# A change to a kernel

A Trainium2 kernel in Tile. Each change is traced through the code before it is run; then its result is given, and at the end why.

## The inputs

From the reference program:

~~~python
D_MODEL = 1024
BATCH = 1
SEQ = 512
DEPTH = 2
HEAD_DIM = 64
ROPE_DIMS = HEAD_DIM // 4
ROPE_THETA = 500000.0
Q_BLOCK = 128
CONV_W = 3
CONV_WIDTH = 512
DIFF_HEADS = 4
DIFF_V_DIM = 2 * HEAD_DIM
NSA_HEADS = 8
NSA_GROUPS = 2
NSA_HPG = NSA_HEADS // NSA_GROUPS
CMP_BLOCK = 32
CMP_STRIDE = 16
SEL_BLOCK = 64
SEL_TOPK = 16
N_LOCAL_SEL = 2
WINDOW = 512
PHI_HIDDEN = 128
BRANCH_WIDTH = 512
N_BRANCHES = 3
D_FF = 2816
ALPHA = (2 * DEPTH) ** 0.25
BETA = (8 * DEPTH) ** -0.25
LN_EPS = 1e-5
NEG = -1e30
BIG = 1e30
COL_SIZES = (CONV_WIDTH, CONV_WIDTH, CONV_WIDTH,
             DIFF_HEADS * 2 * HEAD_DIM, DIFF_HEADS * 2 * HEAD_DIM, DIFF_HEADS * DIFF_V_DIM,
             NSA_HEADS * HEAD_DIM, 6 * NSA_GROUPS * HEAD_DIM, N_BRANCHES * NSA_HEADS,
             N_BRANCHES * D_MODEL)
D_IN = sum(COL_SIZES)
SPLIT_POINTS = tuple(int(c) for c in np.cumsum(COL_SIZES)[:-1])
GRID_W = 64
CTX_LEN = 256
EPS = 1e-6
NEG_2 = -1e30
FOURIER_WIDTH = D_MODEL // 2
NA_KH = 8
def setup_inputs(seed=0):
    out = dict(first_inputs(seed))
    for name, value in second_inputs(seed + 1).items():
        if name != "x":
            out[name + "_2"] = value
    return out
def setup_inputs(seed=0):
    import zlib
    import numpy as np
    out = dict(_drawn_inputs(seed))
    spreads = {}
    factors = {'diff_lambda': 6.265,
     'diff_subln': 8.0,
     'nsa_cmp_pos': 7.435,
     'ffn_conv_b': 5.475,
     'ada_b_2': 2.976,
     'norm1_g_2': 8.0,
     'norm2_g_2': 6.324,
     'ev_q_norm_2': 8.0,
     'ev_k_norm_2': 8.0,
     'ev_sink_2': 8.0,
     'od_q_norm_2': 8.0,
     'od_k_norm_2': 8.0,
     'od_rel_bias_2': 25.041}
    for name, (base, spread) in spreads.items():
        noise = np.random.default_rng([zlib.crc32(name.encode()), seed]).standard_normal(out[name].shape)
        drawn = base * np.exp(spread * noise) if base else spread * noise
        out[name] = __import__('jax').numpy.asarray(drawn.astype(out[name].dtype))
    for name, factor in factors.items():
        out[name] = (out[name] * factor).astype(out[name].dtype)
    return out
~~~

## The kernel

This version passes the check below. Parts that the changes do not touch are left out, as marked.

~~~python
import math
from contextlib import ExitStack
import numpy as np
import concourse.bass as bass
import concourse.tile as tile
from concourse import mybir
F32 = mybir.dt.float32
F32R = mybir.dt.float32r
BF = mybir.dt.bfloat16
AF = mybir.ActivationFunctionType
OP = mybir.AluOpType
AX = mybir.AxisListType
D = 1024
SEQ = 512
NT = SEQ // 128
KT = D // 128
DEPTH = 2
# ... lines 18 to 21 left out
BIG = 3e38
FF = 2816
FFT = FF // 128
PARTS = ((0, 10), (10, 22))
PARTSX = ((0, 8), (8, 16), (16, 22))
PARTSC = ((0, 6), (6, 12), (12, 18), (18, 22))
WRAW = 4
# ... lines 29 to 43 stand in the diff
def raw(ap):
    return ap.bitcast(F32)
class Gen:
    def __init__(self, ctx, tc, t):
        self.nc, self.tc, self.t = tc.nc, tc, t
        p = lambda n, b, **k: ctx.enter_context(tc.tile_pool(name=n, bufs=b, **k))
        self.cp = p("consts", 1)
        self.wp = p("wraw", WRAW)
        self.hp = p("wsplit", WSPLIT)
        self.pp = p("psum", 4, space=bass.MemoryType.PSUM)
        self.dp = p("scratch", 1, space=bass.MemoryType.DRAM)
        self.fq, self.budget, self.todo = [], 0.0, None
        self.bg, self.credit, self.rate = None, 0.0, 0.0
        nc = self.nc
        self.ident = self.const("ident")
        self.mhalf = self.cp.tile([128, 1], F32, name="mhalf", tag="mhalf")
# ... lines 60 to 71 stand in the diff
        return self.tile("R", name, [128, 512], F32R)[:, :n]
    def half(self, new, name, n):
        if name in self.pending:
            return self.pending.pop(name)[:, 256:256 + n]
        self.pending[name] = s = new(name)
        return s[:, :n]
    def FH(self, name, n=256):
        return self.half(self.F, name, n)
    def RH(self, name, n=256):
        return self.half(self.R, name, n)
    def small(self, name, shape, dt=F32, bufs=3):
        return self.ph.tile(list(shape), dt, name=name, tag=name, bufs=bufs)
    def P(self, tag="A", name="ps"):
        return self.pp.tile([128, 512], F32, name=name, tag=tag)
    def const(self, name, dt=F32, pool=None):
        src = self.t["c_" + name]
        pool = pool or self.cp
        if dt is F32:
            b = pool.tile(list(src.shape), F32, name=name, tag=name)
            self.load(b, src)
            return b
        if name not in ("ident",):
            b = pool.tile(list(src.shape), F32, name=name, tag=name)
            self.load(b, src)
        else:
            b = self.ident
        o = pool.tile(list(src.shape), dt, name=name + "n", tag=name + "n")
        self.nc.vector.tensor_copy(o, b)
        return o
    def load(self, dst, src):
        return self.nc.sync.dma_start(dst, src)
    def later(self, gen):
        self.fq.append(gen)
    def fill(self, us):
        self.budget = min(self.budget + us, us)
        while self.budget > 0 and self.fq:
            try:
                self.budget -= next(self.fq[0])
            except StopIteration:
                self.fq.pop(0)
    def drain(self, gen=None):
        if gen is not None:
            for _ in gen:
                pass
# ... lines 116 to 121 stand in the diff
        r = self.wp.tile([128, 1024], F32, name="wr", tag="wr")[:, :n]
        self.load(r, src)
        if held:
            c = shape[2]
            h, l = ([self.R("w" + a, c) for _ in range(shape[1])] for a in "hl")
            for k in range(shape[1]):
# ... lines 128 to 130 left out
        h = self.hp.tile([128, 1024], F32R, name="wh", tag="wh")[:, :n]
        l = self.hp.tile([128, 1024], F32R, name="wl", tag="wl")[:, :n]
        nc.scalar.copy(h, r)
        nc.vector.tensor_sub(l, r, raw(h))
        if self.bg is not None:
            self.credit += self.rate
            while self.credit >= 1.0:
                self.credit -= 1.0
                next(self.bg, None)
        return tuple(a.rearrange("p (a b) -> p a b", b=shape[2]) for a in (h, l))
    def split(self, src, hi, lo, scale=None):
# ... lines 142 to 148 left out
    def split_r(self, src, name, scale=None):
        n = src.shape[-1]
        if n == 512:
            a, b = self.R(name + "h"), self.R(name + "l")
        else:
            t = self.R(name)
            a, b = t[:, :n], t[:, 256:256 + n]
        self.split(src, a, b, scale=scale)
        return a, b
    def mm3(self, out, lh, ll, rh, rl, start, stop):
        mm = self.nc.tensor.matmul
        mm(out, lh, rh, start=start, stop=False)
        mm(out, lh, rl, start=False, stop=False)
        mm(out, ll, rh, start=False, stop=stop)
    def gemm_a(self, src, op, kt, n=SEQ, tag="G"):
        h, l = self.weight(src, (128, kt, 128))
        ps = self.P(tag)[:, :n]
# ... lines 166 to 170 left out
    def gemms_a(self, srcs, op, n=SEQ, tag="G"):
        kt, hd = KT, HEAD
        ws = [self.weight(src, (128, kt, 128)) for src in srcs[:hd]]
        ps = [self.P(tag)[:, :n] for _ in range(hd)]
        for a in range(2):
            ts = slice(a * n // 2, (a + 1) * n // 2)
# ... lines 177 to 181 left out
        for src in srcs[hd:]:
            yield self.get(self.gemm_a(src, op, kt, n))
    def gemm_b(self, srcs, cols, op, nt, done, outer=1, tag="G", head=0, there=None):
        kt = sum(n for _, n in srcs)
        ps = [self.P(tag)[:, :cols] for _ in range(nt)]
        k0, held = 0, []
        def step(i, k, h, l):
            xh, xl = op(k)
            ts = slice(i * 128, i * 128 + 128)
# ... lines 191 to 201 left out
        for c, (src, n) in enumerate(srcs):
# ... lines 203 to 220 left out
    def pairs(self, w, toks, done, whole=False, tag="G"):
        nb = len(toks) // 2
        ps = [self.P(tag) for _ in range(nb)]
        ws = []
        for c in range(2):
# ... lines 226 to 230 left out
            for j, k in ([(j, k) for j in js for k in ks] if whole else [(j, k) for k in ks for j in js]):
                (s, i), (h, l) = toks[j], ws[k // 4]
                ts = slice(i * 128, i * 128 + 128)
# ... lines 234 to 244 left out
    def transposed(self, xn, st, i, perm=False, ab=None):
        nc = self.nc
        for hf in range(2):
# ... lines 248 to 267 left out
            else:
                ts = slice(i * 128, i * 128 + 128)
# ... lines 270 to 272 left out
        for hf in range(2):
# ... lines 274 to 277 left out
        e.tensor_scalar(out, src, scale, eps, op0=OP.mult, op1=OP.add)
        e.tensor_tensor(out, out, self.mhalf.to_broadcast(list(out.shape)), op=OP.pow)
# ... lines 280 to 296 left out
        for hf in range(2):
# ... lines 298 to 318 left out
    def heads_t(self, z, c, ident=None):
        ps = self.P()
        for i in range(len(z)):
            self.nc.tensor.transpose(ps[:, i * 128:i * 128 + 128], z[i][:, c:c + 128], ident or self.ident)
        return ps[:, :len(z) * 128]
    def stack(self, ps, e, key, scale=None):
# ... lines 325 to 328 left out
        new = self.R if n > 256 else self.RH
        def hi(dst):
            if scale is None:
                nc.scalar.copy(dst, ps[own])
            else:
                nc.scalar.activation(dst, ps[own], AF.Copy, scale=scale[own])
        def lo(dst, h):
            if scale is None:
                nc.vector.tensor_sub(dst, ps[own], raw(h))
            else:
                nc.vector.scalar_tensor_tensor(dst, ps[own], scale[own], raw(h), op0=OP.mult, op1=OP.subtract)
        a = new("stk", n)
        hi(a[lower])
        if not key:
            lo(a[upper], a[lower])
            return a
        hi(a[upper])
        b = self.low(n)
        lo(b[lower], a[lower])
# ... lines 348 to 354 stand in the diff
        self.turn[n] += 1
        return self.lows[n][(self.turn[n] - 1) % self.bufs["L"]]
    def scores(self, out, q, k, ks, stop=True):
        mm = self.nc.tensor.matmul
        mm(out, q, k[0][:, ks], start=True, stop=False)
        mm(out, q, k[1][:, ks], start=False, stop=stop)
    def new_e(self):
        a, b, c = self.F("ea"), self.F("eb"), self.FH("ec")
        return [a[:, 0:128], c, a[:, 128:512], b]
    def causal_exp(self, qa, k, sums, fill):
        nc = self.nc
        es = self.new_e()
        for i in (3, 2, 1, 0):
            n = 128 * (i + 1)
            ps = self.P()
            self.scores(ps[:, :n], qa[:, i * 128:i * 128 + 128], k, slice(0, n), False)
            nc.tensor.matmul(ps[:, n - 128:n], self.identb, self.cmask, start=False, stop=True)
            nm = self.small("nmax", [128, 1], bufs=6)
# ... lines 373 to 377 left out
    def causal_pt(self, es, fill):
        nc = self.nc
        hl, where = [], {}
        for b, blocks in enumerate(self.PB):
# ... lines 382 to 393 left out
    def fold(self, y, po, odd, view=None):
        nc = self.nc
        own, oth = (slice(0, 64), slice(64, 128))[::-1 if odd else 1]
        v = view or (lambda a: a)
        nc.scalar.copy(y[own], v(po[oth]))
        nc.vector.tensor_add(y[own], y[own], v(po[own]))
    def over_sums(self, y, rc, ident, view=None):
        n = rc.shape[1]
        rb = self.F("rb") if n == NT else self.FH("rb")
        self.nc.gpsimd.tensor_copy(rb.rearrange("p (a d) -> p a d", d=64),
                                   rc.rearrange("p i e -> p (i e)")[:, :, None].to_broadcast([128, 2 * n, 64]))
        ps = self.P()[:, :n * 128]
        for i in range(n):
            self.nc.tensor.transpose(ps[:, i * 128:i * 128 + 128], rb[:, i * 128:i * 128 + 128], ident)
        v = view or (lambda a: a)
        self.nc.vector.tensor_mul(y, y, v(ps))
    def scale_rows(self, e, f):
        self.nc.vector.tensor_scalar(e, e, f, None, op0=OP.mult)
    def mixer1(self, l, xs, xin, xout, first):
# ... lines 413 to 425 left out
        zc, vst = [None] * NT, [None] * NT
        zq = [None] * NT
# ... lines 428 to 448 left out
        ya, yb, yc = [], [], []
# ... lines 450 to 467 left out
        def branch(b, ys, first=False, last=False):
            if b == 0:
                ys = [self.split_r(y, "ya") for y in ys]
            for j in range(KT):
                if j % 2 == 0:
                    wh, wl = self.weight(t["w_branch"][l, b, j // 2], (128, 4, 256))
# ... lines 474 to 490 left out
        self.drain(diff_proj(0, zd, vd))
# ... lines 492 to 505 left out
        for h in range(4):
# ... lines 507 to 555 left out
            self.drain()
# ... lines 557 to 572 left out
                w = self.wp.tile([128, 1024], F32, name="wr", tag="wr")
# ... lines 574 to 586 left out
        ps = self.P()
        nc.tensor.matmul(ps[:, 0:64], w2[:, 0].rearrange("p a d -> p (a d)"), hid[0], start=True, stop=True)
        kc = self.small("kc", [128, 2, 2, 32], F32R, bufs=1)
# ... lines 590 to 647 left out
            def s1(h, m):
                kk = (ks, kw)[m]
                sums = self.small("nsum", [128, NT])
                es = self.causal_exp(qs[h], kk, sums, NF[0])
                nc.vector.reciprocal(sums, sums)
                nc.vector.tensor_mul(sums, sums, ga[:, :, g * 4 + h, 1 + m])
                return es, sums
            def s2(es, rc):
                for i in range(NT):
                    self.scale_rows(es[i], rc[:, i:i + 1])
                return self.causal_pt(es, NF[1])
# ... lines 659 to 684 left out
        self.drain()
        self.drain(branch(2, yc, last=True))
# ... lines 687 to 695 left out
        for hf in range(2):
# ... lines 697 to 704 left out
            self.drain(self.gemm_b([(t["w_o"][l, hf, c], 2) for c in range(4)], 512, lambda k: mg[k], NT, dn,
                                   outer=OUTER if hf else 1, tag="G" if hf else "A"))
        self.after_all()
    def ffn1(self, l, xin, parts, whole, mid=None):
# ... lines 709 to 720 left out
        for p, (f0, f1) in enumerate(parts):
# ... lines 722 to 725 left out
            for f in range(f0, f1):
                c2 = []
# ... lines 728 to 746 left out
            for hf in range(2):
# ... lines 748 to 758 left out
                if end and hf:
                    self.drain(self.bg)
                    self.bg = None
                self.drain(self.gemm_b([(t["ffn_w_down"][l, hf, f0 // 2 + c], 2) for c in range(nk // 2)], 512,
# ... lines 763 to 765 left out
    def ada(self, l):
        nc, t = self.nc, self.t
        cb = []
# ... lines 769 to 777 left out
        for m in range(48):
            w = self.small("adaw", [128, D], bufs=2)
            self.load(w, t["ada_w_2"][l, m])
            for s in range(2):
# ... lines 782 to 784 left out
                nc.vector.scalar_tensor_tensor(j, w, 1.0, cb[s], op0=OP.mult, op1=OP.mult,
                                               accum_out=acc[s][:, m:m + 1])
# ... lines 787 to 811 left out
        for hf in range(2):
# ... lines 813 to 819 left out
        self.nc.scalar.activation(j, x, AF.Square, scale=1 / 32, accum_out=ss[:, hf:hf + 1])
# ... lines 821 to 838 left out
    def normed(self, z, ps, n, scale=1.0, then=None, pool=False):
# ... lines 840 to 856 left out
    def after_all(self, then=None):
        f, self.todo = self.todo, then
        if f is not None:
            f()
    def rope2(self, z, i, nh, tab):
# ... lines 862 to 866 left out
        for b in range(2):
            for a in range(2):
                e.tensor_mul(t5[:, :, a, b], z5[:, :, a, 1 - b], s5[:, None, a, b].to_broadcast([128, nh, 16]))
        z3 = z.rearrange("p (h d) -> p h d", d=64)
        e.tensor_mul(z3, z3, tab[:, i, 0:1, :].to_broadcast([128, nh, 64]))
# ... lines 872 to 890 stand in the diff
                nc.tensor.transpose(ps[:, o * 128:o * 128 + 128], es[i][0][:, a * 128:a * 128 + 128], ident)
# ... lines 892 to 905 stand in the diff
        u = [[None] * nt for _ in range(2)]
        ux = [[self.xp.tile([128, nt, 512], F32R, name="xu", tag="X", bufs=4) for _ in range(2)]
              for _ in range(2)] if nt == NT else None
        for i in range(nt):
            for gp in range(2):
                ps = self.P("G")
                ts = slice(i * 128, i * 128 + 128)
                for g in range(2):
                    h, l = ff[gp * 2 + g]
                    self.mm3(ps[:, g * 256:g * 256 + 256], h[:, ts], l[:, ts], self.dftc[0], self.dftc[1], True, True)
# ... lines 916 to 918 left out
                else:
                    u[gp][i] = self.split_r(ps, "u")
                yield 2.0
        if not ux:
            ps = [self.P("G")[:, :n] for _ in range(4)]
            for cs in range(2):
                wh, wl = self.weight(dft[cs], (128, nt, n))
# ... lines 926 to 933 left out
        ps = [self.P("G") for _ in range(4)]
        hn, hk = n // 2, nt // 2
        for par in range(2):
            wh, wl = self.weight(dft[par], (128, 2 * hk, hn))
# ... lines 938 to 955 left out
    def gated(self, srcs, op, nt, x, hf, g, tag, outer, after):
        nc = self.nc
        def dn(i, ps):
            if x[i][hf] is None:
                x[i][hf] = self.F("x")
                self.load(x[i][hf], self.xd[i, :, hf])
            self.gate_add(x[i][hf], ps, g[hf])
            if after is not None:
                after(i, hf)
        yield from self.gemm_b(srcs, 512, op, nt, dn, outer=outer, tag=tag)
        if after is not None:
            self.after_all()
# ... lines 968 to 978 left out
    def swiglu(self, l, st, x, g, after, parts):
        nc, t = self.nc, self.t
        op = lambda k: (st.op(0, k), st.op(1, k))
        ctx = st.nt < NT
        for p, (f0, f1) in enumerate(parts):
# ... lines 984 to 996 left out
            last = p == len(parts) - 1
# ... lines 998 to 1022 left out
    def sinks(self):
        sink = self.small("sink", [128, 2, 8], bufs=1)
# ... lines 1025 to 1027 left out
    def even_q(self, st, tabs, zq):
        def done(i, ps):
            zq[i] = self.F("zq")
            self.normed(zq[i], ps, 8, 0.125, tabs and (lambda: self.rope2(zq[i], i, 8, tabs[0])))
# ... lines 1032 to 1035 left out
    def even_kv(self, sc, sx, tab):
        zk, vst = [], []
        def done(b, ps):
            z = self.FH("zk")
            p3 = ps.rearrange("p (a c) -> p a c", a=2)
            def then():
                for a in range(2):
                    self.rope2(z[:, a * 128:a * 128 + 128], b * 2 - 2 + a, 2, tab)
            self.normed(z, p3[:, :, 0:128], 4, 1.0, then if b else None)
            zk.extend((z[:, :128], z[:, 128:]))
            for a in range(2):
                v = self.RH("vst").rearrange("p (g a) -> p g a", g=2)
                self.split(p3[:, a, 128:256].rearrange("p (g d) -> p g d", g=2), v[:, :, 0:64], v[:, :, 64:128])
                vst.append(v)
        self.drain(self.pairs(self.t["ev_w_in_kv_2"], [(sc, i) for i in range(2)] + [(sx, i) for i in range(NT)],
# ... lines 1051 to 1068 left out
    def sink_sum(self, out, nm, sums, sink, h, n):
        nc = self.nc
        sk = self.small("wsk", [128, NT])[:, :n]
        nc.scalar.activation(sk, nm, AF.Exp, bias=sink[:, 0, h:h + 1])
        for s in sums:
            nc.vector.tensor_add(sk, sk, s)
        nc.vector.reciprocal(out, sk)
    def even(self, sc, sx, y):
        nc, t = self.nc, self.t
        gcol = self.small("gcol", [128, 2], bufs=1)
        self.load(gcol, t["ev_qkcol_2"])
        sink = self.sinks()
        tabs = self.gain_tabs()
        zqc, zq, catc, ff, fo = [], [], [None] * KT, ([], []), ([], [])
        self.drain(self.even_q(sc, None, zqc))
        zkc, zk, vc, vst = self.even_kv(sc, sx, tabs[1])
        fill = [self.even_q(sx, tabs, zq), self.even_f((sc, sx), ff), self.fourier(ff[0], 2, t["c_dft256"], fo[0]),
                self.fourier(ff[1], NT, t["c_dft512"], fo[1])]
        for g in fill:
# ... lines 1088 to 1094 stand in the diff
            nm = self.small("cxnm", [128, 2])
            nc.vector.tensor_reduce(nm, ps.rearrange("p (i k) -> p i k", i=2), axis=AX.X, op=OP.max, negate=True)
            nc.vector.tensor_tensor(nm, nm, sink[:, 1, h:h + 1].to_broadcast([128, 2]), op=OP.min)
            e = self.F("e")
            sm = self.small("cxsm", [128, 2])
# ... lines 1100 to 1142 stand in the diff
        self.drain(self.mix_out(0, 1, sc, y, catc, t["ev_w_out_2"]))
        self.drain()
        def rest():
            s2 = Stream(self, sc.pool, 2)
            yield from self.swiglu(0, sc, y, lambda: self.mod(0, 1, 5),
                                   lambda: self.normed_after(y, s2, (1, 1, 0)), PARTSC)
            out.append(s2)
        out = []
# ... lines 1151 to 1188 stand in the diff
            cat[k] = self.split_r(yx[:, k - 4] if k > 3 else fo[1][k], "cat")
        self.drain(self.mix_out(0, 0, sx, None, cat, t["ev_w_out_2"]))
        return out[0]
    def mix_out(self, l, s, st, x, cat, w):
        g = self.mod(l, s, 2)
        ss = [None] * st.nt
        st.new()
        order = (2, 3, 0, 1) if l == 0 else (0, 1, 2, 3)
        keep = x is not None
        x = x or [[self.F("x") for _ in range(2)] for _ in range(NT)]
        if not keep:
            for hf in range(2):
                for i in range(NT):
                    self.load(x[i][hf], self.xd[i, :, hf])
# ... lines 1203 to 1211 left out
        for hf in range(2):
# ... lines 1213 to 1215 left out
    def odd(self, sc, st):
        nc, t = self.nc, self.t
        gcol = self.small("gcol", [128, 2], bufs=1)
        self.load(gcol, t["od_qkcol_2"])
        nc.vector.tensor_scalar(gcol[:, 0:1], gcol[:, 0:1], -0.125, None, op0=OP.mult)
        cat = [None] * KT
        mbs = [self.small(f"nam{i}", [128, 3, 64, 8], bufs=1) for i in range(2)]
        for mb in mbs:
            nc.gpsimd.memset(mb[:, :, 32:], 0.0)
        def proj(gr, zq, zk, vx):
            toks = [(sc, i) for i in range(2)] + [(st, i) for i in range(NT)]
            def zdone(zs):
                def dn(b, ps):
                    z = self.F("z")
                    self.normed(z, ps, 8, pool=True)
                    zs.extend((z[:, :256], z[:, 256:]))
                return dn
            def vdone(b, ps):
                for a in range(2):
                    v = self.R("vs").rearrange("p (h a) -> p h a", h=4)
                    self.split(ps[:, a * 256:a * 256 + 256].rearrange("p (h d) -> p h d", h=4),
                               v[:, :, 0:64], v[:, :, 64:128])
                    vx.append(v)
            yield from self.pairs(t["od_w_in_k_2"][gr], toks, zdone(zk), gr == 0)
            yield from self.pairs(t["od_w_in_q_2"][gr], toks[2:], zdone(zq), gr == 0)
            yield from self.pairs(t["od_w_in_v_2"][gr], toks, vdone, gr == 0)
        w = t["od_w_out_2"]
        x = [[None] * 2 for _ in range(NT)]
# ... lines 1244 to 1261 stand in the diff
            self.after_all()
        def keep(i):
# ... lines 1264 to 1349 stand in the diff
        self.g, self.pool, self.nt, self.n = g, pool, nt, nt * 128
        self.new()
    def new(self):
        if self.nt == NT:
            self.xt = [[self.pool.tile([128, 4, SEQ], F32R, name="xq", tag="X", bufs=4) for _ in range(2)]
                       for _ in range(2)]
        else:
            self.xt = [self.pool.tile([128, KT, self.n], F32R, name="xq", tag="X", bufs=2) for _ in range(2)]
# ... lines 1358 to 1361 left out
def emit(ctx, tc, t):
    g = Gen(ctx, tc, t)
# ... lines 1364 to 1366 left out
    xp = g.xp = ctx.enter_context(tc.tile_pool(name="xt", bufs=4))
    sx = Stream(g, xp, NT)
    for l in range(DEPTH):
        with ExitStack() as c:
# ... lines 1371 to 1385 left out
            s2 = Stream(g, xp, NT)
# ... lines 1387 to 1396 left out
    def rows(n, nt, src):
        y = [[g.small(f"{n}{i}{h}", [128, 512], bufs=1) for h in range(2)] for i in range(nt)]
        for i in range(nt):
            for h in range(2):
                g.load(y[i][h], src[i, :, h])
        return y
    with ExitStack() as cc:
        x2 = cc.enter_context(tc.tile_pool(name="xc", bufs=2))
        with ExitStack() as c:
            g.phase(c, "ffn1", **FFN1B)
            sx, sc = Stream(g, xp, NT), Stream(g, x2, 2)
            def ctx_norm():
                for i in range(2):
                    y = [g.F("y") for _ in range(2)]
                    for h in range(2):
                        g.load(y[h], t["ctx_2"][i, :, h])
                    g.rms_mod(y, sc, i, (0, 1, 0))
            def after():
                return g.ln_rows("ln2", DEPTH - 1), lambda i, x: g.rms_mod(x, sx, i, (0, 0, 0))
            g.ffn1(DEPTH - 1, s2, PARTSX, after, ctx_norm)
        with ExitStack() as c:
            g.phase(c, "even", **EVEN)
# ... lines 1419 to 1425 stand in the diff
        with ExitStack() as c:
            g.phase(c, "effn", **FFN2)
            x = rows("x", NT, g.xd)
            s2 = Stream(g, xp, NT)
            def last():
                def keep(i):
                    for h in range(2):
                        g.load(g.xd[i, :, h], x[i][h])
                return g.normed_after(x, s2, (1, 0, 0), True, keep)
            g.drain(g.swiglu(0, sx, x, lambda: g.mod(0, 0, 5), last, PARTSX))
        with ExitStack() as c:
            g.phase(c, "odd", **ODD)
            g.rident = g.const("rident", pool=g.ph)
            g.namask = g.const("namask", pool=g.ph)
            g.odd(sc, s2)
    with ExitStack() as c:
        g.phase(c, "offn", **FFN2)
        x = rows("x", NT, g.xd)
        def last():
            def dn(i, hf):
                g.load(t["out"][i, :, hf], x[i][hf])
            return dn
        g.drain(g.swiglu(1, s2, x, lambda: g.mod(1, 0, 5), last, PARTSX))
# ... lines 1449 to 1455 left out
def const_arrays2():
# ... lines 1457 to 1466 left out
    for v, (q0, k0) in enumerate(((0, 0), (16, 8), (48, 32))):
        qc = q0 + 15 - q // 8
        c0 = np.clip(qc - 8, 0, 48)[:, None]
        kc = k0 + np.arange(32)[None]
# ... lines 1471 to 1504 left out
def form_a(w):
    L, K, M = w.shape
    return w.reshape(L, K // 128, 128, M // 128, 128).transpose(0, 3, 2, 1, 4).reshape(L, M // 128, 128, K)
def form_b(w, cols=512):
    L, K, N = w.shape
    return (w.reshape(L, K // 256, 2, 128, N // cols, cols).transpose(0, 4, 1, 3, 2, 5)
            .reshape(L, N // cols, K // 256, 128, 2 * cols))
def layout(inp):
    a = {k: np.asarray(v) for k, v in inp.items()}
    L = DEPTH
# ... lines 1515 to 1534 left out
    cb = a["ffn_conv_b"].reshape(L, 1, 2, FFT, 128)
# ... lines 1536 to 1586 left out
~~~

## The check

Each version is built for the chip and then run in the instruction-level simulator with its race detector on. The run must end, and the outputs must be finite and agree with the reference within bounds. A version can fail by a data race, a semaphore race, a deadlock, NaN or inf, wrong values, a read of memory that it has not written, or a refusal by the build. The simulator fills memory that was never written with NaN and refuses most reads of bytes that still belong to an earlier tile. Tile gives a tile its slot at its first write; tiles of one tag take their slots in the order in which the code first writes them, while other ready work may be reordered; a deadlock over slots is found when the kernel is built. The race detector takes semaphore waits and drains, with what follows from them, as order. Queue order serves between TensorE's matmuls and transposes, except in the row-tile case below; on another engine it does not order a compute instruction's write after an earlier compute instruction's read, whatever the distance. It also counts as data races, when nothing orders them, two engines on one PSUM bank and 32-partition quadrant, reads included; two matmuls from different row tiles of one tiling mode into one bank and quadrant; and two Pool instructions in which different Q7 cores both read or both write the same 16 partitions, the cores being counted from each operand's start partition. A wait on an engine's compute instruction covers its earlier compute instructions. Most reads of SBUF or PSUM bytes last written under another tensor's name are refused, padding included.

## Change 1, to the kernel above

~~~diff
--- before.py
+++ after.py
@@ -29,15 +29,16 @@
 WSPLIT = 3
 OUTER = 4
 HEAD = 3
+PAD = 16
 BG = (0.85, -6.0)
 DF = (1.3, 4.0, 1.3, 1.0)
 NF = (1.6, 1.2, 1.2)
-EF = (1.3, 1.3, 1.3)
-OF = (0.85, 0.85, 0.85)
+EF = 1.3
+OF = (1.05, 0.55)
 MIX1 = dict(F=26, R=28, L=4)
 FFN1 = dict(F=18, R=34)
 FFN1B = dict(F=17, R=28)
-CF = (2.0, 3.0)
+CF = 2.5
 EVEN = dict(F=21, R=25, L=2)
 FFN2 = dict(F=18, R=30)
 ODD = dict(F=18, R=23, L=4)
@@ -60,12 +61,15 @@
         nc.vector.memset(self.mhalf, -0.5)
         self.ones = self.cp.tile([128, 1], F32, name="ones", tag="ones")
         nc.vector.memset(self.ones, 1.0)
+        self.pad = self.cp.tile([128, PAD], F32, name="pad", tag="pad")
+        nc.gpsimd.memset(self.pad, 0.0)
     def phase(self, ctx, name, **bufs):
         self.bufs, self.pending = bufs, {}
+        self.sp = ctx.enter_context(self.tc.tile_pool(name=name + "s", bufs=1))
         self.ph = ctx.enter_context(self.tc.tile_pool(name=name, bufs=1))
         self.lows, self.turn = {}, {}
     def tile(self, tag, name, shape, dt=F32):
-        return self.ph.tile(list(shape), dt, name=name, tag=tag, bufs=self.bufs[tag])
+        return self.sp.tile(list(shape), dt, name=name, tag=tag, bufs=self.bufs[tag])
     def F(self, name, n=512):
         return self.tile("F", name, [128, 512])[:, :n]
     def R(self, name, n=512):
@@ -116,6 +120,16 @@
             return
         while self.fq:
             self.drain(self.fq.pop(0))
+    def weave(self, gens, us):
+        gens = [g for g in gens if g is not None]
+        while gens:
+            for g in list(gens):
+                try:
+                    next(g)
+                except StopIteration:
+                    gens.remove(g)
+                else:
+                    self.fill(us)
     def weight(self, src, shape, held=False):
         nc = self.nc
         n = int(np.prod(shape[1:]))
@@ -348,7 +362,8 @@
         return a, b
     def low(self, n):
         if n not in self.lows:
-            self.lows[n] = [self.small(f"low{n}_{i}", [128, n], F32R, bufs=1) for i in range(self.bufs["L"])]
+            self.lows[n] = [self.sp.tile([128, n], F32R, name=f"low{n}_{i}", tag=f"low{n}_{i}", bufs=1)
+                            for i in range(self.bufs["L"])]
             self.turn[n] = 0
             for t in self.lows[n]:
                 self.nc.gpsimd.memset(raw(t[64:128]), 0.0)
@@ -872,19 +887,21 @@
         e.tensor_add(z, z, t)
     WB = tuple(tuple(range(max(0, i - 1), min(NT, i + 2))) for i in range(NT))
     WP = (((0, 0), (0, 1), (3, 2), (3, 3)), ((1, 0), (1, 1), (1, 2)), ((2, 1), (2, 2), (2, 3)))
-    def window_av(self, es, ident, fill, vst, vctx):
+    def window_av(self, es, ident, vst, vctx, done):
         nc = self.nc
         po = self.P()
-        hl, where = [], {}
-        for cb in range(2):
+        last = None
+        def ctx(cb):
             p = self.P()
             for i in range(NT):
                 nc.tensor.transpose(p[:, i * 128:i * 128 + 128], es[i][1][:, cb * 128:cb * 128 + 128], ident)
             ph = self.split_r(p, "pt")
-            self.fill(fill)
-            for a in range(2):
-                nc.tensor.matmul(po, vctx[cb], ph[a], start=(cb == 0 and a == 0), stop=False)
-        for b, blocks in enumerate(self.WP):
+            def av():
+                for a in range(2):
+                    nc.tensor.matmul(po, vctx[cb], ph[a], start=(cb == 0 and a == 0), stop=False)
+            return av
+        def window(b):
+            blocks = self.WP[b]
             ps = self.P()
             for o, (kb, i) in enumerate(blocks):
                 a = self.WB[i].index(kb)
@@ -892,14 +909,23 @@
             n = 128 * len(blocks)
             h, l = self.R("pth", n), self.R("ptl", n)
             self.split(ps[:, :n], h, l)
-            self.fill(fill)
-            for kb in sorted({k for k, _ in blocks}):
-                qs = [i for k, i in blocks if k == kb]
-                o = blocks.index((kb, qs[0])) * 128
-                for a, p in enumerate((h, l)):
-                    nc.tensor.matmul(po[:, qs[0] * 128:qs[-1] * 128 + 128], vst[kb], p[:, o:o + len(qs) * 128],
-                                     start=False, stop=(b == 2 and a == 1))
-        return po
+            def av():
+                for kb in sorted({k for k, _ in blocks}):
+                    qs = [i for k, i in blocks if k == kb]
+                    o = blocks.index((kb, qs[0])) * 128
+                    for a, p in enumerate((h, l)):
+                        nc.tensor.matmul(po[:, qs[0] * 128:qs[-1] * 128 + 128], vst[kb], p[:, o:o + len(qs) * 128],
+                                         start=False, stop=(b == 2 and a == 1))
+            return av
+        for make, b in ((ctx, 0), (ctx, 1), (window, 0), (window, 1), (window, 2)):
+            av = make(b)
+            if last is not None:
+                last()
+            last = av
+            yield
+        last()
+        done(po)
+        yield
     def fourier(self, ff, nt, dft, out):
         nc = self.nc
         n = nt * 128
@@ -1088,7 +1114,7 @@
             self.later(g)
         kt_ = self.heads_t(zkc, 0)
         kc = [self.stack(kt_, g, True, gcol[:, 1:2]) for g in range(2)]
-        def c1(h, qs, rc):
+        def c1(h, qs, rc, es):
             ps = self.P()
             for i in range(2):
                 self.scores(ps[:, i * 256:i * 256 + 256], qs[:, i * 128:i * 128 + 128], kc[h // 4], slice(0, 256))
@@ -1100,43 +1126,44 @@
             for i in range(2):
                 nc.scalar.activation(e[:, i * 256:i * 256 + 256], ps[:, i * 256:i * 256 + 256], AF.Exp,
                                      bias=nm[:, i:i + 1], accum_out=sm[:, i:i + 1])
+            es.append(e)
             self.sink_sum(rc[:, :, h % 2], nm, [sm], sink, h, 2)
-            self.fill(CF[0])
-            return e
-        def c2(h, e, ya):
+            yield
+        def c2(h, es, ya):
+            e = es[0]
             ps = self.P()
             for cb in range(2):
                 for i in range(2):
                     nc.tensor.transpose(ps[:, cb * 256 + i * 128:cb * 256 + i * 128 + 128],
                                         e[:, i * 256 + cb * 128:i * 256 + cb * 128 + 128], self.ident)
             ph, pl = self.split_r(ps, "pt")
-            self.fill(CF[1])
+            yield
             po = self.P()[:, :256]
             for cb in range(2):
                 for a, p_ in enumerate((ph, pl)):
                     nc.tensor.matmul(po, vc[cb][:, h // 4], p_[:, cb * 256:cb * 256 + 256],
                                      start=cb == 0 and a == 0, stop=cb == 1 and a == 1)
             self.fold(ya, po, h % 2)
-        def heads(z, scale, new, s1, s2, cat):
-            qs, ya, rc, prev = {}, {}, {}, None
+        def heads(z, scale, new, s1, s2, cat, us):
+            qs, ya, rc, es = {}, {}, {}, {}
             for h in range(9):
+                j = h // 2
                 if h < 8:
                     if h % 2 == 0:
                         qt = self.heads_t(z, h * 64)
                         for e in range(2):
                             qs[h + e] = self.stack(qt, e, False, scale)
-                        ya[h // 2] = new(h // 2)
-                        rc[h // 2] = self.small(f"rcp{len(z)}", [128, len(z), 2])
-                    es = s1(h, qs[h], rc[h // 2])
-                if prev is not None:
-                    j = (h - 1) // 2
-                    s2(h - 1, prev, ya[j])
-                    if h % 2 == 0:
-                        self.over_sums(ya[j], rc[j], self.ident)
-                        if cat is not None:
-                            cat[4 + j] = self.split_r(ya[j], "cat")
-                prev = es
-        heads(zqc, gcol[:, 0:1], lambda j: self.FH("ya"), c1, c2, catc)
+                        ya[j] = new(j)
+                        rc[j] = self.small(f"rcp{len(z)}", [128, len(z), 2])
+                    es[h] = []
+                self.weave([s2(h - 1, es.pop(h - 1), ya[(h - 1) // 2]) if h else None,
+                            s1(h, qs[h], rc[j], es[h]) if h < 8 else None], us)
+                if h and h % 2 == 0:
+                    j -= 1
+                    self.over_sums(ya[j], rc[j], self.ident)
+                    if cat is not None:
+                        cat[4 + j] = self.split_r(ya[j], "cat")
+        heads(zqc, gcol[:, 0:1], lambda j: self.FH("ya"), c1, c2, catc, CF)
         for g in fill[:3]:
             self.drain(g)
         catc[0:4] = fo[0]
@@ -1151,38 +1178,48 @@
         self.later(rest())
         kt_ = self.heads_t(zk, 0)
         kx = [self.stack(kt_, g, True) for g in range(2)]
-        def s1(h, qs, rc):
+        def s1(h, qs, rc, es):
             g = h // 4
-            es, nms = [], self.small("wnm", [128, NT, 4])
+            nms = self.small("wnm", [128, NT, 4])
             sums = self.small("wsum", [128, NT, 2])
             nc.vector.tensor_copy(nms[:, :, 2], sink[:, 1, h:h + 1].to_broadcast([128, NT]))
+            nc.gpsimd.memset(sums, 0.0)
             for i in range(NT):
                 ql = qs[:, i * 128:i * 128 + 128]
                 k0, n = self.WB[i][0] * 128, len(self.WB[i]) * 128
-                pw, pc = self.P(), self.P()
+                one = n == 256
+                pw = self.P()
+                pc = pw[:, 256:512] if one else self.P()[:, :256]
                 self.scores(pw[:, :n], ql, kx[g], slice(k0, k0 + n), False)
                 if i > 0:
                     nc.tensor.matmul(pw[:, :128], self.identb, self.wmask, start=False, stop=i == NT - 1)
                 if i < NT - 1:
                     nc.tensor.matmul(pw[:, n - 128:n], self.identb, self.cmask, start=False, stop=True)
-                self.scores(pc[:, :256], ql, kc[g], slice(0, 256))
-                nc.vector.tensor_reduce(nms[:, i, 0:1], pw[:, :n], axis=AX.X, op=OP.max, negate=True)
-                nc.vector.tensor_reduce(nms[:, i, 1:2], pc[:, :256], axis=AX.X, op=OP.max, negate=True)
-                nc.vector.tensor_reduce(nms[:, i, 3:4], nms[:, i, 0:3], axis=AX.X, op=OP.min)
-                ew, ec = self.F("ew", n), self.FH("ec")
-                nc.scalar.activation(ew, pw[:, :n], AF.Exp, bias=nms[:, i, 3:4], accum_out=sums[:, i, 0:1])
-                nc.scalar.activation(ec, pc[:, :256], AF.Exp, bias=nms[:, i, 3:4], accum_out=sums[:, i, 1:2])
-                es.append((ew, ec))
-                self.fill(EF[0])
-            self.sink_sum(rc[:, :, h % 2], nms[:, :, 3], [sums[:, :, 0], sums[:, :, 1]], sink, h, NT)
-            return es
+                self.scores(pc, ql, kc[g], slice(0, 256))
+                nm = nms[:, i, 3:4]
+                if one:
+                    nc.vector.tensor_reduce(nms[:, i, 0:1], pw, axis=AX.X, op=OP.max, negate=True)
+                    nc.vector.tensor_tensor(nm, nms[:, i, 0:1], nms[:, i, 2:3], op=OP.min)
+                    e = self.F("ew")
+                    nc.scalar.activation(e, pw, AF.Exp, bias=nm, accum_out=sums[:, i, 0:1])
+                    es.append((e[:, :256], e[:, 256:]))
+                else:
+                    nc.vector.tensor_reduce(nms[:, i, 0:1], pw[:, :n], axis=AX.X, op=OP.max, negate=True)
+                    nc.vector.tensor_reduce(nms[:, i, 1:2], pc, axis=AX.X, op=OP.max, negate=True)
+                    nc.vector.tensor_reduce(nm, nms[:, i, 0:3], axis=AX.X, op=OP.min)
+                    ew, ec = self.F("ew", n), self.FH("ec")
+                    nc.scalar.activation(ew, pw[:, :n], AF.Exp, bias=nm, accum_out=sums[:, i, 0:1])
+                    nc.scalar.activation(ec, pc, AF.Exp, bias=nm, accum_out=sums[:, i, 1:2])
+                    es.append((ew, ec))
+                if i == NT - 1:
+                    self.sink_sum(rc[:, :, h % 2], nms[:, :, 3], [sums[:, :, 0], sums[:, :, 1]], sink, h, NT)
+                yield
         def s2(h, es, ya):
             g = h // 4
-            po = self.window_av(es, self.ident, EF[1], [v[:, g] for v in vst], [v[:, g] for v in vc])
-            self.fold(ya, po, h % 2)
-            self.fill(EF[2])
+            return self.window_av(es, self.ident, [v[:, g] for v in vst], [v[:, g] for v in vc],
+                                  lambda po: self.fold(ya, po, h % 2))
         yx = self.xp.tile([128, 4, SEQ], F32, name="yx", tag="X", bufs=4)
-        heads(zq, None, lambda j: yx[:, j], s1, s2, None)
+        heads(zq, None, lambda j: yx[:, j], s1, s2, None, EF)
         self.drain()
         cat = [None] * KT
         for k in (4, 5, 6, 7, 0, 1, 2, 3):
@@ -1244,18 +1281,21 @@
         def out_part():
             g.extend(self.mod(1, 0, 2))
             for hf in range(2):
-                yield from self.gated([(w[hf, c], 2) for c in range(3)], lambda k: cat[k], NT, x, hf, g, "G", 1, None)
-            ws.extend(self.weight(w[hf, 3], (128, 2, 512)) for hf in range(2))
+                yield from self.gated([(w[hf, c], 2) for c in range(2)], lambda k: cat[k], NT, x, hf, g, "G", 1, None)
+            ws.extend([None, self.weight(w[hf, 3], (128, 2, 512))] for hf in range(2))
         def out_end():
             st.new()
             after = self.normed_after(x, st, (1, 0, 1), False, keep)
+            for hf in range(2):
+                ws[hf][0] = self.weight(w[hf, 2], (128, 2, 512), True)
             for i in range(NT):
                 for hf in range(2):
                     ps = self.P("G")
-                    for kk in range(2):
-                        ts = slice(i * 128, i * 128 + 128)
-                        self.mm3(ps, cat[6 + kk][0][:, ts], cat[6 + kk][1][:, ts], ws[hf][0][:, kk], ws[hf][1][:, kk],
-                                 kk == 0, kk == 1)
+                    ts = slice(i * 128, i * 128 + 128)
+                    (h2, l2), (h3, l3) = ws[hf]
+                    for k, (wh, wl) in enumerate(((h2[0], l2[0]), (h2[1], l2[1]), (h3[:, 0], l3[:, 0]),
+                                                  (h3[:, 1], l3[:, 1]))):
+                        self.mm3(ps, cat[4 + k][0][:, ts], cat[4 + k][1][:, ts], wh, wl, k == 0, k == 3)
                         yield 0.65
                     self.gate_add(x[i][hf], ps, g[hf])
                     after(i, hf)
@@ -1264,86 +1304,86 @@
             for hf in range(2):
                 self.load(self.xd[i, :, hf], x[i][hf])
         g, ws = [], []
+        def stacks(zq, zk, hp):
+            qt = self.heads_t(zq, hp * 128, self.rident)
+            q2 = [self.stack(qt, e, False, gcol[:, 0:1]) for e in range(2)]
+            kt_ = self.heads_t(zk[2:], hp * 128)
+            k2 = [self.stack(kt_, e, True, gcol[:, 1:2]) for e in range(2)]
+            kt_ = self.heads_t(zk[:2], hp * 128)
+            c2 = [self.stack(kt_, e, True, gcol[:, 1:2]) for e in range(2)]
+            return [(q2[e], k2[e], c2[e]) for e in range(2)]
+        def s1(h, stk, rc, es):
+            qs, kx, kc = stk
+            bias = self.small("nab", [128, 3, 256], bufs=2)
+            src = t["od_rel_bias_2"][h]
+            for v in range(3):
+                self.load(bias[:, v, :249], bass.AP(tensor=src.tensor, offset=src.offset + (16, 8, 0)[v],
+                                                    ap=[[1, 16], [31, 8], [1, 249]]))
+            mb = mbs[h % 2]
+            nc.gpsimd.tensor_sub(mb[:, :, 0:31], self.namask[:, :, 0:31],
+                                 bias[:, :, 0:248].rearrange("p v (r c) -> p v c r", c=31))
+            nc.gpsimd.tensor_sub(mb[:, :, 31], self.namask[:, :, 31], bias[:, :, 31:249:31])
+            sums = self.small("osum", [128, NT, 2])
+            nc.gpsimd.memset(sums, 0.0)
+            for i in range(NT):
+                ql = qs[:, i * 128:i * 128 + 128]
+                k0 = (0, 64, 192, 256)[i]
+                ps = self.P()
+                self.scores(ps[:, :256], ql, kx, slice(k0, k0 + 256))
+                self.scores(ps[:, 256:], ql, kc, slice(0, 256))
+                nm = self.small("onm", [128, 1], bufs=6)
+                nc.vector.tensor_tensor_reduce(out=ps, in0=ps, in1=mb[:, (0, 1, 1, 2)[i]].rearrange("p c r -> p (c r)"),
+                                               op0=OP.add, op1=OP.min, scale=1.0, scalar=BIG, accum_out=nm)
+                if i in (0, 3):
+                    e = self.F("ew")
+                    nc.scalar.activation(e, ps, AF.Exp, bias=nm, scale=-1.0, accum_out=sums[:, i, 0:1])
+                    es.append((e[:, :256], e[:, 256:]))
+                else:
+                    ew, ec = self.F("ew", 384), self.FH("ec")
+                    nc.gpsimd.memset(ew[:, 0:64], 0.0)
+                    nc.gpsimd.memset(ew[:, 320:384], 0.0)
+                    nc.scalar.activation(ew[:, 64:320], ps[:, :256], AF.Exp, bias=nm, scale=-1.0,
+                                         accum_out=sums[:, i, 0:1])
+                    nc.scalar.activation(ec, ps[:, 256:], AF.Exp, bias=nm, scale=-1.0,
+                                         accum_out=sums[:, i, 1:2])
+                    es.append((ew, ec))
+                if i == NT - 1:
+                    nc.vector.tensor_add(sums[:, :, 0], sums[:, :, 0], sums[:, :, 1])
+                    nc.vector.reciprocal(rc[:, :, h % 2], sums[:, :, 0])
+                yield
+        def s2(h, es, vx, y):
+            hl = h % 4
+            return self.window_av(es, self.rident, [v[:, hl] for v in vx[2:]], [v[:, hl] for v in vx[:2]],
+                                  lambda po: self.fold(y.rearrange("p (r c) -> p r c", r=8), po, h % 2,
+                                                       lambda a: a.rearrange("p (c r) -> p r c", r=8)))
+        def over(j):
+            self.over_sums(y[j].rearrange("p (r c) -> p r c", r=8), rc[j], self.rident,
+                           lambda a: a.rearrange("p (c r) -> p r c", r=8))
+            cat[j] = self.split_r(y[j], "cat")
         new = lambda: ([], [], [])
         nxt = new()
         self.drain(proj(0, *nxt))
-        for gr in range(4):
-            zq, zk, vx = nxt
-            nxt = new()
-            self.later(proj(gr + 1, *nxt) if gr < 3 else out_part())
-            st_ = {}
-            def stacks(hp):
-                qt = self.heads_t(zq, hp * 128, self.rident)
-                q2 = [self.stack(qt, e, False, gcol[:, 0:1]) for e in range(2)]
-                kt_ = self.heads_t(zk[2:], hp * 128)
-                k2 = [self.stack(kt_, e, True, gcol[:, 1:2]) for e in range(2)]
-                kt_ = self.heads_t(zk[:2], hp * 128)
-                c2 = [self.stack(kt_, e, True, gcol[:, 1:2]) for e in range(2)]
-                for e in range(2):
-                    st_[hp * 2 + e] = q2[e], k2[e], c2[e]
-            def s1(hl, rc):
-                h = gr * 4 + hl
-                qs, kx, kc = st_[hl]
-                bias = self.small("nab", [128, 3, 256], bufs=2)
-                src = t["od_rel_bias_2"][h]
-                for v in range(3):
-                    self.load(bias[:, v, :249], bass.AP(tensor=src.tensor, offset=src.offset + (16, 8, 0)[v],
-                                                        ap=[[1, 16], [31, 8], [1, 249]]))
-                mb = mbs[hl % 2]
-                nc.gpsimd.tensor_sub(mb[:, :, 0:31], self.namask[:, :, 0:31],
-                                     bias[:, :, 0:248].rearrange("p v (r c) -> p v c r", c=31))
-                nc.gpsimd.tensor_sub(mb[:, :, 31], self.namask[:, :, 31], bias[:, :, 31:249:31])
-                es = []
-                sums = self.small("osum", [128, NT, 2])
-                nc.gpsimd.memset(sums, 0.0)
-                for i in range(NT):
-                    ql = qs[:, i * 128:i * 128 + 128]
-                    k0 = (0, 64, 192, 256)[i]
-                    ps = self.P()
-                    self.scores(ps[:, :256], ql, kx, slice(k0, k0 + 256))
-                    self.scores(ps[:, 256:], ql, kc, slice(0, 256))
-                    nm = self.small("onm", [128, 1], bufs=6)
-                    nc.vector.tensor_tensor_reduce(out=ps, in0=ps, in1=mb[:, (0, 1, 1, 2)[i]].rearrange("p c r -> p (c r)"),
-                                                   op0=OP.add, op1=OP.min, scale=1.0, scalar=BIG, accum_out=nm)
-                    if i in (0, 3):
-                        e = self.F("ew")
-                        nc.scalar.activation(e, ps, AF.Exp, bias=nm, scale=-1.0, accum_out=sums[:, i, 0:1])
-                        es.append((e[:, :256], e[:, 256:]))
-                    else:
-                        ew, ec = self.F("ew", 384), self.FH("ec")
-                        nc.gpsimd.memset(ew[:, 0:64], 0.0)
-                        nc.gpsimd.memset(ew[:, 320:384], 0.0)
-                        nc.scalar.activation(ew[:, 64:320], ps[:, :256], AF.Exp, bias=nm, scale=-1.0,
-                                             accum_out=sums[:, i, 0:1])
-                        nc.scalar.activation(ec, ps[:, 256:], AF.Exp, bias=nm, scale=-1.0,
-                                             accum_out=sums[:, i, 1:2])
-                        es.append((ew, ec))
-                    self.fill(OF[0])
-                nc.vector.tensor_add(sums[:, :, 0], sums[:, :, 0], sums[:, :, 1])
-                nc.vector.reciprocal(rc[:, :, hl % 2], sums[:, :, 0])
-                return es
-            def s2(hl, es, y):
-                po = self.window_av(es, self.rident, OF[1], [v[:, hl] for v in vx[2:]], [v[:, hl] for v in vx[:2]])
-                self.fold(y.rearrange("p (r c) -> p r c", r=8), po, hl % 2,
-                          lambda a: a.rearrange("p (c r) -> p r c", r=8))
-                self.fill(OF[2])
-            y, rc, prev = {}, {}, None
-            for hl in range(5):
-                if hl < 4:
-                    if hl % 2 == 0:
-                        stacks(hl // 2)
-                        y[hl // 2] = self.F("ya")
-                        rc[hl // 2] = self.small("orc", [128, NT, 2])
-                    es = s1(hl, rc[hl // 2])
-                if prev is not None:
-                    j = (hl - 1) // 2
-                    s2(hl - 1, prev, y[j])
-                    if hl % 2 == 0:
-                        self.over_sums(y[j].rearrange("p (r c) -> p r c", r=8), rc[j], self.rident,
-                                       lambda a: a.rearrange("p (c r) -> p r c", r=8))
-                        cat[gr * 2 + j] = self.split_r(y[j], "cat")
-                prev = es
-            self.drain()
+        stk, y, rc, es, vs = {}, {}, {}, {}, {}
+        av = lambda h: s2(h, es.pop(h), vs.pop(h), y[h // 2])
+        for h in range(17):
+            gr, hl = divmod(h, 4)
+            if h and hl == 0:
+                self.weave([av(h - 1)], OF[gr == 4])
+                over(h // 2 - 1)
+            if h < 16:
+                if hl == 0:
+                    self.drain()
+                    (zq, zk, vx), nxt = nxt, new()
+                    self.later(proj(gr + 1, *nxt) if gr < 3 else out_part())
+                if h % 2 == 0:
+                    stk[h], stk[h + 1] = stacks(zq, zk, hl // 2)
+                    y[h // 2] = self.F("ya")
+                    rc[h // 2] = self.small("orc", [128, NT, 2])
+                es[h], vs[h] = [], vx
+                self.weave([av(h - 1) if hl else None, s1(h, stk.pop(h), rc[h // 2], es[h])], OF[gr == 3])
+                if hl == 2:
+                    over(h // 2 - 1)
+        self.drain()
         self.drain(out_end())
 class Stream:
     def __init__(self, g, pool, nt):
@@ -1419,7 +1459,8 @@
             y = rows("y", 2, t["ctx_2"])
             g.rope2t = g.const("rope2t", pool=g.ph)
             g.wmask = g.const("wmask", BF, pool=g.ph)
-            w = g.const("dftc", pool=g.ph)
+            w = g.F("dftc", 256)
+            g.load(w, t["c_dftc"])
             g.dftc = [g.small(f"dftc{i}", [128, 256], F32R, bufs=1) for i in range(2)]
             g.split(w, *g.dftc)
             sc = g.even(sc, sx, y)
~~~

### Trace

1. Inventory in diff order.
 - Constants: `PAD`, scalar `EF` and `CF`, `OF = (1.05, 0.55)`. EVEN (F=21, R=25) and ODD (F=18, R=23) are unchanged.
 - `pad` tile, 64 bytes, Pool memset.
 - Pool `self.sp` now holds F, R and the lows.
 - `weave` round-robins generators, with a `fill` after each successful step.
 - `window_av` becomes a generator; each `av` is called one step after its `make`.
 - `c1`, `c2` and `heads` are rewritten over `weave`.
 - Even `s1`: for n == 256, window and context scores share one bank, and `sums` is zeroed.
 - `out_part` takes chunks 0 and 1. `out_end` takes chunk 2 (held) and chunk 3, reading cat[4..7].
 - The odd loop runs over `range(17)` with `weave`.
 - `dftc` is staged in an F tile.

2. `pad`, `sp`, `dftc`. `pad` is written and not read in the printed lines. The F tile for `dftc` is loaded under its own name before `g.split`. The lows only change pool, and their memset remains. These close.

3. Shared bank in even `s1`. WB lengths are 2, 3, 3, 2, so i=0 and i=3 share.
 - For i=3: scores into columns 0:256, `wmask` into 0:128, then `scores(pc, ...)` with start=True into 256:512. Does that start spoil columns 0:256? The Trainium skill (PSUM page) says that the first-matmul flag clears bits of the whole bank, not data.
 - Nothing accumulates into 0:256 afterwards: the mask matmuls come before `self.scores(pc, ql, kc[g], ...)`. Closed.
 - `nc.vector.tensor_reduce(nms[:, i, 0:1], pw, ...)` covers both halves; the min with `nms[:, i, 2:3]` adds the sink. `sums[:, i, 1]` is not accumulated for i=0 and 3, but `nc.gpsimd.memset(sums, 0.0)` writes it. `nms[:, i, 1]` is unwritten there, and the three-wide reduction reading it runs only in the other arm.

4. `heads` indices. h=0: no s2. h=2: s2(1) into ya[0], s1(2) with rc[1], then j=0 for `over_sums`. h=8: j=4, `s2(7)` into ya[3], then j=3. Each list popped from `es` was completed by the previous weave. Indices close.

5. Even slots, x part. F: es falls from 6 tiles per head to 5 (four `ew`, one shared `ec`). R: vectors 3, keys 2+1, queries 2, window splits at most 4, which is 12 before the filler's tiles, against 25. The filler lines are partly left out; no overrun is visible.

6. `out_end` arithmetic. cat[4+k] for k=0..3 pairs with h2[0], h2[1], h3[:,0], h3[:,1]; start at k=0, stop at k=3. Chunk 2 covers cat 4 and 5, chunk 3 covers 6 and 7. `held=True` yields lists, indexed as such. Values are consistent.

7. Odd, R slots, 23 available. Per item:
 - `v = self.R("vs")`: six tiles per group.
 - `stacks`: q2 gives 2 R, k2 gives 2 R (partners in lows), c2 at n=256 gives two halves of 1 R. Total 5.
 - `cat[j] = self.split_r(y[j], "cat")` at 512 columns: 2 R each.
 - Each window step: 2 R (`pt`, or `pth` and `ptl`).
 
 Old code, group 3, hl=2: cat 0..5 = 12, vx = 6, stacks = 5, total 23. `s1(2)` ran whole, freeing q and k of that head, leaving 3; then `s2(1)` took 2: 12+6+3+2 = 23. The passing code therefore sits exactly at the limit.

8. New code, h=12. `over(5)` has run, so cat holds 12; vx 6; stacks 5; total 23. hl is 0, so `av` is None and only s1 runs. It fits.

9. h=13. s1(13) needs q, k and c: 3. `av(12)` takes 2 for ctx 0: 12+6+3+2 = 23. ctx 1 wants 2 more. Is this stuck? The matmuls of ctx 0 follow ctx 1's split in code, yet do not depend on it. They need `po`, the next tag-A bank after ctx 1's `p`, and banks are free. They can run ahead and free 2 R. Step 2 of this weave closes.

10. h=14. `stk[h], stk[h + 1] = stacks(...)` precedes the weave: 12+6+5 = 23, full. The weave then starts with `av(13)`: ctx 0 transposes into `p`, and `split_r(p, "pt")` needs an R slot. Who can free one?
 - q and k of head 14: only after s1(14) i=3 has read them. q, k and c of head 15 live longer.
 - vx: read by av(13) to av(15).
 - cat 4 and 5: read in `out_end`.
 - cat 0..3: freed after `out_part`'s hf=1 matmuls.

11. Can s1(14) run ahead to i=3? Tag-A first writes in code order: p (ctx 0), s1 i=0 `ps`, p (ctx 1), `po`, s1 i=1 `ps`, and so on. `po` is first written by `nc.tensor.matmul(po, vctx[cb], ph[a], ...)`, which needs `ph` of ctx 0, the very tile waiting for R. The `ps` of i=1 may not be first written before `po`. So i=1 waits on `po`, `po` on `ph`, `ph` on an R slot, and that slot on i=3. The cycle closes inside this path.

12. Can `out_part` break it? It must finish hf=0 for all four token tiles, releasing the four G banks, before hf=1 can free cat 0..3.
 - Finishing hf=0 needs `x[i][hf] = self.F("x")`, first written in code order among F tiles.
 - Budget at 0.55 per fill: h=12 gives 4 fills (2.2), h=13 gives 4+6 = 10 (5.5), 7.7 in all. hf=0 has 2 chunks × 2 k × 4 tiles = 16 products; at the 0.65 that `out_end` prints for such a product, 10.4. The costs inside `gemm_b` are left out, so this figure is inferred.
 - The x tiles then fall about five fills into h=14, after s1's i=1 `ew` in F order. The `ec` of i=1, first written by an Exp of the blocked `ps`, waits, so the x tiles wait too, and hf=1 is out of reach.

13. Other odd points. `weave([av(h - 1)])` at group ends runs before `self.drain()`, so the old group's vx dies before the new stacks. `es` and `vs` keys match. `over(h // 2 - 1)` is called for each j from 0 to 7 once. Masks alternate by h%2 as before. `Tile`-made waits cover the reordered accesses, so no unordered pair shows.

14. Weighing. Arithmetic and indices hold, and the riskiest value change, the shared score bank, closes on its issue order. What remains is the h=14 cycle: R is full before the weave, and the old order that ran s1 whole before the window is gone. It depends on counts from printed lines, supported by the old peak of exactly 23, plus the inferred fill cost. The forecast is that the build reports a deadlock over slots.

Verdict before the run: it deadlocks (chance of passing: 14 in 100).

### Result

The version deadlocked.

~~~text
DeadlockException: Deadlock detected!
Tile wh_29348 (needed by I-29350, InstTensorCopy from kernel.py::147) is waiting for a slot of tag 'wh' (without tag= or offset=, a tile's tag is its name) of pool 'wsplit' (bufs=3); all of that tag's slots are held by wh_29048, wh_29189, wh_29342.
Tile wr_29695 (needed by I-29696, InstDMACopy from kernel.py::106) is waiting for a slot of tag 'wr' (without tag= or offset=, a tile's tag is its name) of pool 'wraw' (bufs=4); all of that tag's slots are held by wr_29346, wr_29372, wr_29382, wr_29689.
Tile pth_28947 (needed by I-28949, InstTensorCopy from kernel.py::158) is waiting for a slot of tag 'R' of pool 'odds' (bufs=23); all of that tag's slots are held by cath_26193, cath_26557, cath_27224, cath_27591, cath_28252, cath_28619, catl_26194, catl_26558, catl_27225, catl_27592, catl_28253, catl_28620, stk_28910, stk_28913, stk_28921, stk_28925, stk_28932, vs_28626, vs_28629, vs_28632, vs_28635, vs_28638, vs_28641.
Tile ps_29045 (needed by I-29094, InstMatmult from kernel.py::174) is waiting for a slot of tag 'G' of pool 'psum' (bufs=4); all of that tag's slots are held by ps_28704, ps_29042, ps_29043, ps_29044.
If the tiles on a line above must be live at the same time, raise bufs= for their tag or give some of them another tag.
  line 1624, in kernel: with tile.TileContext(nc) as tc, ExitStack() as ctx:
~~~

## Trying a fix

Steps 10 and 11 found it. The 23 holders in `odds` are twelve `cath`/`catl`, six `vs` and five `stk`; `pth_28947` is ctx 0 of `av(13)`. The patch runs window 13 before the h=14 stacks; at h=15, after `over(6)`, it completes `s1` before window 14.

~~~diff
--- before.py
+++ after.py
@@ -1376,4 +1376,7 @@
                     (zq, zk, vx), nxt = nxt, new()
                     self.later(proj(gr + 1, *nxt) if gr < 3 else out_part())
+                prev = [av(h - 1)] if hl else []
+                if h == 14:
+                    self.weave(prev, OF[1])
                 if h % 2 == 0:
                     stk[h], stk[h + 1] = stacks(zq, zk, hl // 2)
@@ -1381,5 +1384,8 @@
                     rc[h // 2] = self.small("orc", [128, NT, 2])
                 es[h], vs[h] = [], vx
-                self.weave([av(h - 1) if hl else None, s1(h, stk.pop(h), rc[h // 2], es[h])], OF[gr == 3])
+                now = [s1(h, stk.pop(h), rc[h // 2], es[h])]
+                if h == 15:
+                    self.weave(now, OF[1])
+                self.weave(prev + now, OF[gr == 3])
                 if hl == 2:
                     over(h // 2 - 1)
~~~

At h=14 the window starts from 18 R tiles, and the stacks then reach 23. After `over(6)` the count is again 14+6+3 = 23; `s1(15)` runs whole and leaves 20 before window 14. The number of fills is unchanged, and F peaks near 16 of 18 with four x tiles. The R count is firm; the pace of `out_part`, the eight held R tiles in `out_end`, and races or values never yet run are the risks. Chance of passing: 77 in 100.

The patched version passed the check.

The pass confirms that, with window 13 ahead of the h=14 stacks and `s1(15)` whole before window 14, every slot is granted; it was not run on a chip. Neither hunk was tested alone, so the need for the h=15 one rests on the count. The patch cures the fault for the check and gives up the overlap of the two stages in those two heads. The forecast's F peak and the pace of `out_part` rest partly on left-out lines.

## Why change 1 failed

The deciding rule is that tiles of one tag get their slots in first-write order; it comes from the check's statement. Before the change the loop ran `s1` whole ahead of the window work, so the q and k tiles of the new head were free before the window asked for its pair, and no score bank of that head stood behind `po`.

On a chip. The build stops while the instructions are being ordered, so no program exists and nothing reaches a chip.

The trace in hindsight. The forecast was right. Steps 7, 10 and 11 decided it, and they hold. Step 12 rested on costs inside `gemm_b` that are left out and on a guess that the `x` tiles fall behind a blocked `ec`. The message shows no F tile waiting for a slot, so that link is unconfirmed. Step 12 was also too broad in holding back hf=0 for all the token tiles: `ps_29042` to `ps_29044` hold three of the four G banks, so three earlier banks had been released and `ps_28704` alone was left of them. Those three are banks of hf=1, which had therefore begun; its fourth, `ps_29045`, was waiting in G, so hf=1 could not finish and free cat 0..3. Step 5 left the even phase's filler uncounted; the patched version passed with EVEN unchanged, so those slots suffice. Step 10 stopped at h=14; by the same count h=15 is full again once `over(6)` has made its pair, unless `out_part` has freed earlier ones by then.

To carry over. When a change interleaves two stages that ran one after the other, recount each tag's live tiles at every interleaved step, and check whether the work that would free a slot needs a tile that must be first written after the waiting tile, or after one that depends on it.
